# A change to a kernel

A Trainium2 kernel in raw Bass. Each change is traced through the code before it is run; then its result is given, and at the end why.

## The inputs

From the reference program:

~~~python
D_MODEL = 1024
BATCH = 1
SEQ = 1024
DEPTH = 2
DEC_BATCH = 8
DEC_SEQ = 4
PAST_LEN = 2048
PAGE_SIZE = 128
N_EVEN = (DEPTH + 1) // 2
N_ODD = DEPTH // 2
W_CONV = D_MODEL // 2
CONV_WIDTH = 31
N_HEADS = 8
HEAD_DIM = 64
KV_HEADS = 2
GROUP = N_HEADS // KV_HEADS
W_ATTN = N_HEADS * HEAD_DIM
KV_W = 2 * KV_HEADS * HEAD_DIM
CMP_STRIDE = 16
CMP_BLOCK = 2 * CMP_STRIDE
SEL_BLOCK = 64
N_SEL = 16
WINDOW = 512
Q_BLOCK = 128
W_POOL = D_MODEL
POOL_WINDOWS = (2, 4, 8, 16)
N_POOL_GROUPS = 4
POOL_GROUP_W = W_POOL // N_POOL_GROUPS
POOL_MAX = 16
LN_EPS = 1e-5
NEG_INF = -1e30
SEL_FORCE = 1e9
DEEPNORM_ALPHA = (2 * DEPTH) ** 0.25
DEEPNORM_BETA = (8 * DEPTH) ** -0.25
EVEN_SPLITS = (W_CONV, W_CONV, W_CONV, W_ATTN, KV_W, KV_W, KV_W, 3 * N_HEADS, W_ATTN)
E_IN = 3 * W_CONV + 2 * W_ATTN + 3 * KV_W + 3 * N_HEADS
kernel_name = 'hybrid_conv_nsa_pool_decoder_step'
~~~

The reference program's inputs, by name, type and shape:

~~~text
x_prompt: float32 [1, 1024, 1024]
x_sample: float32 [8, 4, 1024]
cache_kv_cmp: float32 [1, 160, 128, 2, 2, 64]
cache_kv_sel: float32 [1, 160, 128, 2, 2, 64]
state_win_kv: float32 [1, 8, 512, 2, 2, 64]
state_conv: float32 [1, 8, 30, 512]
state_pool: float32 [1, 8, 15, 1024]
page_table: int32 [8, 16]
w_in_even: float32 [1, 1024, 3352]
w_cmp: float32 [1, 32, 2, 2, 64]
conv_w: float32 [1, 31, 512]
conv_b: float32 [1, 512]
conv_ln_g: float32 [1, 512]
conv_ln_b: float32 [1, 512]
w_out_even: float32 [1, 1024, 1024]
w_in_odd: float32 [1, 1024, 2048]
w_pool_grp: float32 [1, 4, 256, 256]
pool_scale: float32 [1, 1024]
w_out_odd: float32 [1, 1024, 1024]
ln_g: float32 [2, 1024]
ln_b: float32 [2, 1024]
~~~

## The kernel

This version passes the check below. Parts that the changes do not touch are left out, as marked.

~~~python
from contextlib import ExitStack
import numpy as np
import concourse.bass as bass
from concourse import mybir
F32 = mybir.dt.float32
F32R = mybir.dt.float32r
BF16 = mybir.dt.bfloat16
I32 = mybir.dt.int32
ALU = mybir.AluOpType
ACT = mybir.ActivationFunctionType
AX = mybir.AxisListType.X
P = 128
D = 1024
SEQ = 1024
DB, DS = 8, 4
NSAMP = DB * DS
T = SEQ + NSAMP
CH = T // 3
KT = D // P
NTT = SEQ // P + 1
WC = 512
CW = 31
HD = 64
GROUP = 4
PAST, PAGE = 2048, 128
NPG = PAST // PAGE
CSTR = 16
NCP = SEQ // CSTR - 1
NCS = (PAST + DS) // CSTR - 1
# ... lines 30 to 43 left out
VW = PMAX - 1 + SEQ
VS = PMAX - 1 + DS
# ... lines 46 to 58 left out
def program(nc, x_prompt, x_sample, cache_kv_cmp, cache_kv_sel, state_win_kv, state_conv, state_pool, page_table,
# ... lines 60 to 63 left out
    with ctx:
# ... lines 65 to 67 left out
        def at(name, shape, dt, off):
            return nc.alloc_sbuf_tensor_at(name, shape, dt, offset=base + off)
# ... lines 70 to 74 left out
        PS = ctx.enter_context(nc.psum_tensor("PS", [P, 8, 512], F32))
# ... lines 76 to 83 left out
        Y = at("Y", [P, 4, T], F32, 147936)
# ... lines 85 to 104 left out
        ident = const("ident", [P, P])
# ... lines 106 to 108 left out
        ULAST_AT = cur[0]
# ... lines 110 to 118 left out
        VC = at("VC", [64, P], F32, ULAST_AT)
# ... lines 120 to 153 left out
        TM = at("TM", [P, NTT, 768], F32, 164832)
# ... lines 155 to 232 left out
        s_rowt, s_rowc, s_rowst, s_winst, s_tap0 = sems("s_rowt", "s_rowc", "s_rowst", "s_winst", "s_tap0")
# ... lines 234 to 238 left out
        def low(eng, m):
# ... lines 240 to 243 left out
        def pool_program(po):
# ... lines 245 to 259 left out
            def gather(n):
# ... lines 261 to 293 left out
        def act_program(act):
# ... lines 295 to 356 left out
            def square(n):
# ... lines 358 to 361 left out
                act.activation(SQ[:, n % NSQ, :], Y[:, i, c * CH:c * CH + CH], ACT.Square).then_inc(s_sq, 1)
            def deviation(c):
                act.wait_ge(s_sqr, 4 * c + 4)
                act.activation(RSTD[:, c, :], PS[:, LN_BANK[1][c], 0:CH], ACT.Sqrt, bias=EPSC[:, :]).then_inc(s_stdc, 1)
# ... lines 366 to 379 left out
            for m in range(NM + 1):
# ... lines 381 to 394 left out
                elif m == 20:
                    act.wait_ge(s_ut, 1)
                    act.activation(UROW[0:CW - 1, 0, :], PS[0:CW - 1, 6, :], ACT.Copy).then_inc(s_ue, 1)
                    act.activation(UROW[:, 1, :], PS[0:NSAMP, 7, :], ACT.Copy).then_inc(s_ue, 1)
                elif m == 21:
                    act.wait_ge(s_vct, 1)
                    act.activation(VC[0:NCP, :], PS[0:NCP, 6, 0:P], ACT.Copy).then_inc(s_vc, 1)
                elif m == 23:
                    act.wait_ge(s_gt, 1)
                    act.activation(GTOK[:, 0:8, :], PS[:, 7, 0:192].rearrange("p (t g) -> p t g", g=24), ACT.Copy)
                    act.activation(GTOK[0:NSAMP, 8, :], PS[0:NSAMP, 7, 192:216], ACT.Copy).then_inc(s_gtok, 1)
# ... lines 406 to 424 left out
            act.activation(TM[0:NSAMP, 8, 384:768], PS[0:NSAMP, 7, 0:384], ACT.Copy).then_inc(s_tma, 1)
            act_late(act)
        def dve_program(v):
# ... lines 428 to 469 left out
            def compress_half(p, x, w):
# ... lines 471 to 477 left out
                rows = PS[:, 6 + x, :].rearrange("p (b n) -> p b n", b=4)[:, :, w:w + NCS]
# ... lines 479 to 484 left out
            def compress_prompt():
                v.wait_ge(s_ev, 2 + M_KV + 2)
                for x in range(2):
# ... lines 488 to 494 left out
                    v.tensor_tensor(KCT[:, x, 0:NCP], AB[:, 0:NCP], AB[:, 65:128], ALU.add).then_inc(s_kct, 1)
# ... lines 496 to 514 left out
            TAPS = [(pair, t, i) for pair in range(2) for t in range(1, CW) for i in (2 * pair, 2 * pair + 1)]
            done = [0]
            def taps(n):
                for c in range(done[0], min(done[0] + n, len(TAPS))):
                    pair, t, i = TAPS[c]
# ... lines 520 to 550 left out
            for c in range(3):
                v.wait_ge(s_mean, c + 1)
                cols = slice(c * CH, c * CH + CH)
# ... lines 554 to 556 left out
            for c in range(3):
                cols = slice(c * CH, c * CH + CH)
                v.wait_ge(s_stdc, c + 1)
                link(v.reciprocal(RSTD[:, c, :], RSTD[:, c, :]))
                for i in range(4):
                    v.tensor_tensor(Y[:, i, cols], Y[:, i, cols], RSTD[:, c, :], ALU.mult).then_inc(s_yn, 1)
# ... lines 563 to 566 left out
        def pe_program(pe):
            pe.wait_ge(s_const, 1)
            def turn_small():
# ... lines 570 to 574 left out
                pe.transpose(PS[:, 7, 200:208], PSR[:, :], ident[0:8, 0:8]).then_inc(s_small, 1)
# ... lines 576 to 607 left out
            def first(c, kks):
# ... lines 609 to 633 left out
            first(2, range(KT)).then_inc(s_mm, 1)
# ... lines 635 to 703 left out
            pe.transpose(PS[0:NCP, 6, 0:P], KCT[:, 1, 0:NCP], ident[:, :]).then_inc(s_vct, 1)
# ... lines 705 to 720 left out
            for n in range(5):
# ... lines 722 to 725 left out
                else:
                    if n == 3:
                        pe.wait_ge(s_stdc, 2)
                    for t in range(2):
                        for a in range(2):
                            ins = pe.transpose(PS[:, 3 + n, (2 * t + a) * P:(2 * t + a) * P + P], KV[:, 3 + 2 * a, tok(2 * n + t)],
                                               ident[:, :])
                ins.then_inc(s_tmt, 1)
            pe_late(pe)
        (s_sc, s_nm, s_exp, s_rc, s_scl, s_tpt, s_pted, s_ptea, s_pv, s_om, s_oh, s_ol) = sems(
# ... lines 736 to 743 stand in the diff
        CMPB, SELBR, WINB = 0, 1, 2
        UNITS = [(qt, gp, br) for qt in (3, 2, 1, 0, 4, 5, 6, 7) for gp in range(2) for br in (SELBR, WINB, CMPB)]
        NP = 2 * len(UNITS)
        NO = 2 * (SEQ // P)
        QBD = at("QBD", [P, DB, 32], F32, 122496)
        SE = at("SE", [P, 64], F32, 125568)
        GR = STAT[:, 36:42].rearrange("p (a c) -> p a c", a=2)
        TCOL = SE[:, 6:7]
        C4 = SE[:, 7:11]
        NM4 = SE[:, 11:15]
        WM4 = SE[:, 15:19]
        EMX, ENM, EDN, ERC = (SE[:, 27 + 4 * i:31 + 4 * i] for i in range(4))
# ... lines 756 to 762 stand in the diff
        RG = at("RG", [P, NFREE, NFREE], F32, 192480)
        RE = at("RE", [P, NFREE, NFREE], F32, 196096)
        RING = at("RING", [P, 2, 4, 1024], F32, 126720)
        KTS = [at(f"KTS{i}", [P, 512], F32, o) for i, o in enumerate((114048, 116096, 101376, 103424))]
        SS = at("SS", [P, PAST + NSAMP], F32, 192480)
        SW = at("SW", [P, WIN + NSAMP], F32, 200800)
# ... lines 769 to 774 stand in the diff
                return PTS[:, n:n + k, :] if n < 8 else TM[:, n - 8:n - 8 + k, 256:384]
            return PTW[:, n - 16:n - 16 + k, :] if n < 18 else TM[:, 8, P * (n - 18):P * (n - 18 + k)].rearrange("p (j r) -> p j r", j=k)
        def window(b):
            return TM[:, 4 * (b % 2):4 * (b % 2) + 4, 0:256]
        (s_qbd, s_gr, s_wc0, s_wc1, s_cnm, s_cex, s_pcn, s_rank, s_snm, s_eex, s_ern, s_esc, s_pvb,
# ... lines 780 to 785 left out
        def key_tiles(u):
            qt, _, br = UNITS[u]
            return {SELBR: list(range(qt + 1)), WINB: list(range(max(0, qt - 4), qt + 1)), CMPB: [0]}[br]
        def nkeys(u):
            return NCP if UNITS[u][2] == CMPB else P * len(key_tiles(u))
# ... lines 791 to 797 stand in the diff
            if br == CMPB:
                return mask_cmp[:, 56 - 8 * qt:56 - 8 * qt + NCP]
            if br == WINB and qt >= 4:
                return MASKW[:, :]
            return MASKC[:, SEQ - n:SEQ]
        NB = 4
        row_bank, row_waits, holder, nxt = [], [], {}, 0
        for j in range(2 * NP):
            n = banks_each(j // 4)
            nxt = (nxt + n - 1) // n * n % NB
            row_waits.append(max(holder.get(nxt + i, -1) for i in range(n)))
            row_bank.append(nxt)
            for i in range(n):
# ... lines 811 to 942 stand in the diff
                return s_cex, 2
            return s_xe, filled[x] - (filled[x] > filled[("csc",)])
        def scores_of(p, h):
            u, b0 = p // 2, row_bank[2 * p + h]
# ... lines 947 to 954 stand in the diff
            return slice(64 * pair, 64 * pair + 64)
# ... lines 956 to 974 stand in the diff
                    pe.wait_ge(*emptied(BANK7[filled[x] - 2]))
            def sample(x):
                if x[0] == "csc":
                    pe.wait_ge(s_qbd, 1)
                    pe.wait_ge(s_kcts, 1)
# ... lines 980 to 996 left out
                elif x[0] == "kt":
                    _, b, i = x
# ... lines 999 to 1019 left out
                elif x[0] == "pt":
                    _, a, i = x
# ... lines 1022 to 1031 left out
                elif x[0] == "pv":
                    _, a, part = x
# ... lines 1034 to 1040 left out
                    four = range(4 * a, 4 * a + 4)
# ... lines 1042 to 1064 left out
                    ins.then_inc(s_pvb if part == PV_PARTS - 1 else s_pvq, 1)
                elif x[0] == "ot":
                    bank7_free(x)
                    pe.transpose(PS[:, 7, 0:P], OS[:, x[1], :], ident[:, :]).then_inc(s_xf, 1)
            pe.wait_ge(s_ev, 2 + NM + 1)
            values_from = next(p for p in range(NP) if max(row_bank[2 * p:2 * p + 2]) + banks_each(p // 2) > 3)
            for ev in order["PE"]:
                if ev == ("S", values_from):
                    values_copied(pe)
                if ev[0] == "S":
                    p = ev[1]
                    u = p // 2
                    qt, gp, br = UNITS[u]
                    g = 2 * gp + p % 2
                    k0, nk = P * key_tiles(u)[0], nkeys(u)
                    for b in range(0, nk, 512):
                        w = min(512, nk - b)
# ... lines 1082 to 1127 stand in the diff
                    act.wait_ge(s_cnm, 1)
                    for a in range(2):
                        act.activation(PC[:, a, 0:NCS], PS[:, 7, a * P:a * P + NCS], ACT.Exp, bias=ENM[:, a:a + 1], scale=SCALE,
                                       accum_out=EDN[:, a:a + 1]).then_inc(s_cex, 1)
                elif x[0] == "sexp":
                    _, a, k = x
                    act.wait_ge(s_snm, a + 1)
                    half = (PAST + NSAMP) // 2
                    t, i, total = ((SS[:, 0:half], 2, EDN[:, 2:3]), (SS[:, half:], 2, EDN2[:, :]), (SW[:, :], 3, EDN[:, 3:4]))[k]
                    act.activation(t, t, ACT.Exp, bias=ENM[:, i:i + 1], scale=-1.0, accum_out=total).then_inc(s_eex, 1)
                elif x[0] == "take" and x[1][0] in ("pct", "kt", "pt"):
                    x = x[1]
                    act.wait_ge(s_xf, bank7_filled(x))
                    if x[0] == "pct":
                        ins = copy(PTC[:, :, :], PS[:, 7, 0:2 * P].rearrange("p (a r) -> p a r", a=2))
                    elif x[0] == "kt":
                        act.wait_ge(s_rank, 2)
                        ins = copy(KTS[x[1] % 4][:, :], PS[:, 7, :])
                    elif x[2] < 4:
                        ins = copy(turned(4 * x[2], 4), PS[:, 7, :].rearrange("p (j r) -> p j r", j=4))
                    elif x[2] == 4:
# ... lines 1149 to 1161 stand in the diff
                    act_out_weights(act, 0, (ev[1],))
                else:
                    sample(ev)
        def dve_attention(v, link):
            def recip(p):
                c = stat(p, 0)
                d = DEN[:, c:c + 2]
                v.wait_ge(s_exp, 2 * p + 2)
                if UNITS[p // 2][2] == CMPB:
                    link(v.tensor_scalar(d, d, 1e-30, None, ALU.max))
                v.reciprocal(RCP[:, c:c + 2], d).then_inc(s_rc, 1)
            def lowest(out, in0, mask, acc):
                return v.tensor_tensor_reduce(out=out, in0=in0, in1=mask, scale=-SCALE, scalar=1e27, op0=ALU.add, op1=ALU.min,
                                              accum_out=acc)
            def sample(x):
                if x[0] == "cmax":
                    v.wait_ge(s_xf, filled[("csc",)])
# ... lines 1179 to 1188 left out
                elif x == ("take", ("gs",)):
                    v.wait_ge(s_gr, 32)
                    link(v.memset(M32[:, :, :], 0.0))
                    v.wait_ge(s_xf, filled[("gs",)])
# ... lines 1193 to 1199 left out
                elif x[0] == "rank":
                    _, a, n = x
# ... lines 1202 to 1219 left out
                elif x[0] == "low":
                    a = x[1]
                    v.wait_ge(*emptied(("new", a)))
# ... lines 1223 to 1228 left out
                elif x[0] == "take":
# ... lines 1230 to 1241 left out
                    elif x[0] == "scw":
# ... lines 1243 to 1245 left out
                        lowest(SW[r, 0:WIN], PS[r, 7, :], MASKC[r, 0:WIN], LOW[r, 5:6]).then_inc(s_xe, 1)
                    elif x[0] == "new":
                        lowest(SS[:, PAST:], PS[:, 7, 0:NSAMP], NEWM[:, a, :], LOW[:, 4:5])
                        lowest(SW[:, WIN:], PS[:, 7, NSAMP:2 * NSAMP], NEWM[:, a, :], LOW[:, 6:7]).then_inc(s_xe, 1)
                    else:
                        for h in range(2):
                            hb = HD * h
                            o = BG[hb:hb + HD, :, SEQ + 16 * a:SEQ + 16 * a + 16].rearrange("p g (b t) -> p b g t", t=DS)
                            src = PS[hb:hb + HD, 7, 0:P].rearrange("p (b h g t) -> p b h g t", b=4, h=2, g=GROUP)[:, :, h]
                            ins = v.tensor_tensor(o, src, o, ALU.mult)
                        ins.then_inc(s_xe, 1)
            v.wait_ge(s_masks, 1)
# ... lines 1258 to 1273 stand in the diff
                    i = ev[1]
                    v.wait_ge(s_ah, i + 1)
                    v.tensor_tensor(XL[:, i, :], Y[:, i, :], XHf[:, i, :], ALU.subtract).then_inc(s_al, 1)
                elif ev[0] == "queries":
                    dve_queries(v, link)
                elif ev[0] == "wol":
                    v.wait_ge(s_pvq, PV_PARTS)
# ... lines 1281 to 1285 left out
            v.wait_ge(s_om, NO)
# ... lines 1287 to 1308 left out
        def pool_attention(po, link):
            def gather(a, q):
# ... lines 1311 to 1316 left out
            for ev in order["POOL"]:
                if ev[0] == "C":
# ... lines 1319 to 1321 left out
                    qt, gp, br = UNITS[u]
                    po.wait_ge(s_rc, p + 1)
                    for h in range(2):
                        c = (GROUP * h + 2 * gp + p % 2) * 3 + br
                        x = probs(u, 2 * (p % 2) + h, 0, nkeys(u))
                        po.tensor_scalar(x, x, RCP[:, stat(p, h):stat(p, h) + 1], GTOK[:, qt, c:c + 1], ALU.mult, ALU.mult)\
                            .then_inc(s_scl, 1)
                elif ev[0] == "sscale":
                    _, a, i = ev
                    x = (SS, SW)[i]
                    po.wait_ge(s_ern, a + 1)
                    po.wait_ge(s_scl, 2 * scaled_pairs)
# ... lines 1334 to 1338 left out
                elif ev[0] == "gather":
                    _, a, q = ev
                    if q >= 4:
                        po.wait_ge(s_pvq, 5 * a + q - 2)
                    elif q >= 2:
                        po.wait_ge(s_xf, bank7_filled(("kt", 4 * a + 3, q - 2)))
# ... lines 1345 to 1349 left out
                elif ev[0] == "cast":
# ... lines 1351 to 1353 left out
                    po.tensor_copy(XH[:, i, :], Y[:, i, :]).then_inc(s_ah, 1)
                elif ev[0] == "wol":
                    po.wait_ge(s_pvq, PV_PARTS)
# ... lines 1357 to 1360 left out
        def sp_windows_again(sp):
            for a in range(2):
                sp.wait_ge(s_xf, bank7_filled(("kt", 4 * a + 1, 4)))
# ... lines 1364 to 1369 left out
        def dve_queries(v, link):
            v.wait_ge(s_tmt, 5)
            link(v.memset(QBD[:, :, :], 0.0))
            for h in range(2):
                hb = HD * h
# ... lines 1375 to 1377 left out
        def dve_prep(v, link):
# ... lines 1379 to 1384 left out
            new = NEWM[:, :, :].rearrange("p a (b t) -> p (a b) t", t=DS)
            link(v.tensor_tensor(new, new, NM4.unsqueeze(1).to_broadcast([P, 2 * DB, DS]), ALU.add))
        (s_prep,) = sems("s_prep")
        def pool_prep(po, link):
# ... lines 1389 to 1391 left out
            new = NEWM[:, :, :].rearrange("p a (b t) -> p a b t", t=DS)
# ... lines 1393 to 1406 left out
        def dve_join(v):
            def low(tt):
# ... lines 1409 to 1423 left out
        R = [at("R0", [P, 3, D], F32, 134144), at("R1", [P, 3, D], F32, 139520)]
# ... lines 1425 to 1428 left out
        OUT = dict(zip(names, sems(*[f"s_o_{n}" for n in names])))
        LEFT = dict(xs=3, wor0=48, wor1=48, wor2=48, wor3=48, woh=KT, wol=KT // 2, gb=32, xr0=16 * 5, xr1=16 * 4, y=NTT + 1, res=NTT, var=NTT, std=NTT,
                    aff=NTT, xt=0, xh=0, xl=0, st0=48, st1=48, st2=48)
        def wait_out(eng, layer, name, value):
            eng.wait_ge(OUT[name], value + (LEFT[name] if layer else 0))
        def wait_wol(eng, layer, kk):
            if layer:
                wait_out(eng, 1, "wol", kk + 1)
            else:
                eng.wait_ge(OUT[("wol", "wod")[kk % 2]], kk // 2 + 1)
# ... lines 1439 to 1443 left out
        def sp_out_loads(sp, layer):
            s = OUT
            def rows():
# ... lines 1447 to 1450 left out
            if layer == 0:
# ... lines 1452 to 1462 left out
                for kk in range(4, KT):
                    if kk >= 6:
                        wait_wol(sp, 0, kk - 4)
                    else:
                        wait_out(sp, 0, "woh", kk - 3)
                    for h in range(2):
                        r0 = WC + (GROUP * h + kk - 4) * HD
                        sp.dma_start(raw_out(0, kk)[HD * h:HD * h + HD, :], W_OUT[0][r0:r0 + HD, :]).then_inc(s[f"wor{kk % 4}"], 16)
# ... lines 1471 to 1486 left out
        def sp_out_tiles(sp, layer):
            s = OUT
            for tt, tile in enumerate(TILES):
# ... lines 1490 to 1494 left out
                sp.dma_start(RES_OUT[layer](tile), R[layer][0:n, tt % 3, :]).then_inc(s[f"st{tt % 3}"], 16)
# ... lines 1496 to 1502 left out
        def act_out_weights(act, layer, kks=range(KT)):
            s = OUT
            for kk in kks:
# ... lines 1506 to 1509 left out
                act.activation(WOH[:, kk, :], raw_out(layer, kk), ACT.Copy).then_inc(s["woh"], 1)
        def dve_out_weight(v, kk):
            wait_out(v, 0, "woh", kk + 1)
# ... lines 1513 to 1516 left out
        def pool_out_samples(po, layer):
            po.wait_ge(*((s_ml, KT) if layer else (s_ol, NTT)))
            po.memset(XS[:, :, 0:NSAMP].bitcast(F32), 0.0).then_inc(OUT["xs"], 1)
            for i, x in enumerate((XH, XL)):
                po.tensor_copy(XS[:, :, NSAMP * (i + 1):NSAMP * (i + 2)], x[:, :, SEQ:T]).then_inc(OUT["xs"], 1)
        def pool_out_weight(po, layer, kk):
            wait_out(po, layer, "woh", kk + 1)
            if layer and kk:
                po.wait_ge(s_ml, kk)
            po.tensor_tensor(WOL[:, kk, :], raw_out(layer, kk), WOH[:, kk, :].bitcast(F32), ALU.subtract).then_inc(OUT["wol"], 1)
# ... lines 1527 to 1568 left out
        def pe_out(pe, layer):
            s = OUT
            def turn(tt):
                n = ntok(TILES[tt])
                wait_out(pe, layer, "aff", tt + 1)
                if tt >= 2:
                    wait_out(pe, layer, "xl", 2 * (tt - 1))
                for hf in range(2):
                    for j in range(4):
                        ins = pe.transpose(PS[:, 4 + 2 * (tt % 2) + hf, j * P:j * P + n],
                                           R[layer][0:n, tt % 3, (4 * hf + j) * P:(4 * hf + j + 1) * P], ident[0:n, 0:n])
                    ins.then_inc(s["xt"], 1)
# ... lines 1581 to 1613 left out
        def dve_out(v, link, layer):
            s = OUT
            def low(tt):
# ... lines 1617 to 1623 left out
            for tt in range(NTT):
# ... lines 1625 to 1634 left out
                if tt == NTT - 1:
                    for hf in range(2):
                        half = slice(512 * hf, 512 * hf + 512)
# ... lines 1638 to 1689 left out
        V = at("V", [P, KT, VW + DB * VS], F32, 67584)
# ... lines 1691 to 1972 left out
        def _(sp):
            sp_program(sp)
        @block.gpsimd
        def _(po):
            pool_program(po)
        @block.scalar
        def _(act):
            act_program(act)
        @block.vector
        def _(v):
            dve_program(v)
        @block.tensor
        def _(pe):
# ... lines 1986 to 1992 left out
def kernel(**inputs):
# ... lines 1994 to 1997 left out
    for name in _INS:
        a = np.ascontiguousarray(inputs[name])
        arrays["in_" + name] = a
        args.append(nc.dram_tensor("in_" + name, a.shape, mybir.dt.from_np(a.dtype), kind="ExternalInput").ap())
    for i, shape in enumerate(_OUTS):
        args.append(nc.dram_tensor(f"out_{i}", shape, F32, kind="ExternalOutput").ap())
# ... lines 2004 to 2006 left out
~~~

## The check

Each version is built for the chip and then run in the instruction-level simulator with its race detector on. The run must end, and the outputs must be finite and agree with the reference within bounds. A version can fail by a data race, a semaphore race, a deadlock, NaN or inf, wrong values, a read of memory that it has not written, or a refusal by the build. The simulator fills memory that was never written with NaN and refuses most reads of bytes that still belong to an earlier tile.

## Change 1, to the kernel above

~~~diff
--- before.py
+++ after.py
@@ -736,8 +736,8 @@
             "s_sc", "s_nm", "s_exp", "s_rc", "s_scl", "s_tpt", "s_pted", "s_ptea", "s_pv", "s_om", "s_oh", "s_ol")
         PRS = at("PRS", [P, GROUP, SEQ], F32, 16896)
         PRW = at("PRW", [P, GROUP, WIN + P], F32, 50688)
-        PRC = at("PRC", [P, GROUP, 64], F32, 60928)
-        PT = [at(f"PT{i}", [P, 512], F32, o) for i, o in enumerate((61952, 64000, 123520))]
+        PRC = [at(f"PRC{x}", [P, 64], F32, o) for x, o in enumerate((67072, 67328, 126112, 126368))]
+        PT = [at("PT0", [P, 2, 512], F32, 60928), at("PT1", [P, 2, 14624], F32, 65024)]
         MASKC = at("MASKC", [P, SEQ], BF16, 202976)
         MASKW = at("MASKW", [P, WIN + P], BF16, 205024)
         NMX, DEN, RCP = (STAT[:, 12 * i:12 * i + 12] for i in range(3))
@@ -756,7 +756,6 @@
         EDN2 = SE[:, 44:45]
         TI = at("TI", [P, 8], I32, 125824)
         NEWM = at("NEWM", [P, 2, NSAMP], F32, 125856)
-        PTN = at("PTN", [NSAMP, 2, P], F32, 66048)
         LOW = at("LOW", [P, 8], F32, 126624)
         GSM = at("GSM", [P, P], F32, 192480)
         LT = at("LT", [P, NFREE, NFREE], F32, 114048)
@@ -769,6 +768,7 @@
         PTS = at("PTS", [P, 8, P], F32, 159488)
         PTW = at("PTW", [P, 2, P], F32, 163584)
         M128, PC, PTC, OS = (TM[:, 2 * i:2 * i + 2, 512:640] for i in range(4))
+        PTN = TM[0:NSAMP, 8, 256:768].rearrange("p (j r) -> p j r", j=2)[:, :, 0:P]
         M32, CNT, SCR = (TM[:, 2 * i:2 * i + 2, 256:288] for i in range(3))
         def turned(n, k):
             if n < 16:
@@ -791,7 +791,9 @@
         def banks_each(u):
             return -(-nkeys(u) // 512)
         def probs(u, x, k0, n):
-            return {SELBR: PRS, WINB: PRW, CMPB: PRC}[UNITS[u][2]][:, x, k0:k0 + n]
+            if UNITS[u][2] == CMPB:
+                return PRC[x][:, k0:k0 + n]
+            return {SELBR: PRS, WINB: PRW}[UNITS[u][2]][:, x, k0:k0 + n]
         def mask_of(u):
             qt, _, br = UNITS[u]
             n = nkeys(u)
@@ -811,132 +813,177 @@
                 holder[nxt + i] = j
             nxt = (nxt + n) % NB
         TURNS = [(u, i) for u in range(len(UNITS)) for i in range(len(key_tiles(u)))]
-        unit_last_turn = {u: t for t, (u, i) in enumerate(TURNS)}
+        PAIRED = []
+        for q in range(0, len(UNITS), 3):
+            ts = [t for t, (u, i) in enumerate(TURNS) if q <= u < q + 3]
+            PAIRED += [ts[k:k + 2] for k in range(0, len(ts), 2)]
+        last_turn = {TURNS[t][0]: k for k, ts in enumerate(PAIRED) for t in ts}
         PV_PARTS = 6
-        todo = {e: {} for e in ("PE", "DVE", "ACT", "POOL")}
-        def step(engine, kind, what, ns, *after):
-            todo[engine].setdefault(kind, []).append((what, ns, [x for x in after if x]))
+        PE_END, SOON, FREED = 210, 140, 60
+        BY_ROWS, WHOLE, BY_QUARTERS, BY_HALVES = "64 rows", "128 by 128", "32 columns", "64 columns"
+        SWITCH, NEAR = 150, 150
+        SCALE_NS = {63: 430, 128: 446, 256: 670, 384: 712, 512: 945, 640: 874, 768: 978, 896: 1087, 1024: 1194}
+        todo, about = {e: {} for e in ("PE", "DVE", "ACT", "POOL")}, {}
+        def step(engine, kind, what, ns, *after, mode=None):
+            todo[engine].setdefault(kind, []).append(what)
+            about[what] = (engine, kind, ns, [x for x in after if x], mode)
+        def turn(kind, what, blocks, after, copied):
+            step("PE", kind, what, 62 * blocks, *after, mode=BY_ROWS)
+            step("ACT", "P", ("ACT", what), 120 + 60 * blocks, (what, PE_END), *copied)
+            step("DVE", "P", ("DVE", what), 130 + 70 * blocks, (what, PE_END), *copied)
         for p in range(NP):
             u, n = p // 2, nkeys(p // 2)
-            step("PE", "S", ("S", p), 120 + 1.8 * n, *{("E", w // 2, w % 2) for w in row_waits[2 * p:2 * p + 2] if w >= 0})
+            step("PE", "S", ("S", p), max(10 + 1.67 * n, 160), *{(("M", w // 2, w % 2), SOON) for w in row_waits[2 * p:2 * p + 2] if w >= 0},
+                 mode=BY_ROWS)
             for h in range(2):
-                step("DVE", "M", ("M", p, h), 110 + 1.06 * n, ("S", p))
-                step("ACT", "E", ("E", p, h), 250 + 0.84 * n, ("M", p, h), ("T", unit_last_turn[u - 3]) if u >= 3 else None)
-            step("DVE", "R", ("R", p), 170 if UNITS[u][2] != CMPB else 450, ("E", p, 1))
-            step("POOL", "C", ("C", p), 660 + 1.7 * n, ("R", p))
-        for t, (u, i) in enumerate(TURNS):
-            step("PE", "T", ("T", t), 520, ("C", 2 * u), ("C", 2 * u + 1), ("P", t - 2) if t >= 2 else None)
-            step("PE", "V", ("V", t), 550, ("P", t), ("O", u // 3 - 1) if u % 3 == 0 and i == 0 and u else None)
+                step("DVE", "M", ("M", p, h), 120 + 1.05 * n, (("S", p), PE_END), (("T", last_turn[u - 3]), FREED) if u >= 3 else None)
+                step("ACT", "E", ("E", p, h), 280 + 0.84 * n, (("M", p, h), 195))
+            step("DVE", "R", ("R", p), 165 if UNITS[u][2] != CMPB else 460, (("E", p, 1), SOON))
+            step("POOL", "C", ("C", p), 2 * SCALE_NS[n] - 60, (("R", p), 100))
+        for k, ts in enumerate(PAIRED):
+            u = TURNS[ts[-1]][0]
+            turn("T", ("T", k), 4 * len(ts), ((("C", 2 * u), 160), (("C", 2 * u + 1), 160)), ((("V", k - 2), FREED),) if k >= 2 else ())
+            fresh = TURNS[ts[0]][1] == 0 and TURNS[ts[0]][0] % 3 == 0
+            step("PE", "V", ("V", k), 420 * len(ts), (("ACT", ("T", k)), SOON), (("DVE", ("T", k)), SOON),
+                 (("O", u // 3 - 1), SOON) if fresh and k else None, mode=BY_HALVES)
         for n in range(NO):
-            step("DVE", "O", ("O", n), 420, ("V", unit_last_turn[3 * n + 2]))
+            step("DVE", "O", ("O", n), 420, (("V", last_turn[3 * n + 2]), PE_END))
         step("DVE", "Q", ("queries",), 1800)
         for i in range(4):
-            step("POOL", "A", ("cast", i), 1030)
-            step("DVE", "H", ("H", i), 1250, ("cast", i))
-        RANK_LAG = 1000
+            step("POOL", "A", ("cast", i), 1290)
+            step("DVE", "H", ("H", i), 1690, (("cast", i), 100))
         BANK7 = []
         bank7 = [None]
-        def fill(x, ns, *after):
-            step("PE", "X", x, ns, bank7[0], *after)
+        def fill(x, ns, *after, mode=BY_QUARTERS):
+            step("PE", "X", x, ns, bank7[0], *after, mode=mode)
             if x[0] != "pv" or x[2] == PV_PARTS - 1:
                 BANK7.append(x)
         def take(engine, x, ns, *after):
-            step(engine, "X", ("take", x), ns, x, *after)
-            bank7[0] = ("take", x)
-        fill(("csc",), 1200, ("queries",))
-        step("DVE", "X", ("cmax",), 800, ("csc",))
-        step("ACT", "X", ("cexp",), 750, ("cmax",))
-        bank7[0] = ("cexp",)
-        step("DVE", "X", ("cnorm",), 800, ("cexp",))
-        fill(("gs",), 800, ("cnorm",))
-        take("DVE", ("gs",), 1400)
-        fill(("pct",), 400, ("take", ("gs",)))
-        take("ACT", ("pct",), 450)
+            step(engine, "X", ("take", x), ns, (x, PE_END), *after)
+            bank7[0] = (("take", x), SOON)
+        def copied(x):
+            return (("ACT", x), SOON), (("DVE", x), SOON)
+        fill(("csc",), 430, (("queries",), SOON))
+        step("DVE", "X", ("cmax",), 900, (("csc",), PE_END))
+        step("ACT", "X", ("cexp",), 750, (("cmax",), 100))
+        bank7[0] = (("cexp",), SOON)
+        step("DVE", "X", ("cnorm",), 900, (("cexp",), 100))
+        fill(("gs",), 440, (("cnorm",), SOON), mode=WHOLE)
+        take("DVE", ("gs",), 1500)
+        fill(("pct",), 220, (("take", ("gs",)), SOON), mode=WHOLE)
+        take("ACT", ("pct",), 380)
         step("POOL", "X", ("gather", 0, 0), 5000)
         step("POOL", "X", ("prep",), 3300)
-        step("POOL", "X", ("gather", 0, 1), 5000, ("H", 3))
-        step("DVE", "X", ("prep2",), 1000, ("prep",))
+        step("POOL", "X", ("gather", 0, 1), 5000, (("H", 3), 100))
+        step("DVE", "X", ("prep2",), 1100, (("prep",), 130))
         for a in range(2):
             for n in range(6):
-                step("DVE", "X", ("rank", a, n), 1050 if n < 5 else 450, ("prep",),
-                     ("late", ("rank", a, n - 1) if n else ("rank", 0, 5), RANK_LAG) if a or n else None)
+                step("DVE", "X", ("rank", a, n), 1090 if n < 5 else 700, (("prep",), 130))
         for a in range(2):
             four = range(4 * a, 4 * a + 4)
             def key_tile(b, i):
-                fill(("kt", b, i), 520, ("late", ("gather", a, i), 7500) if i < 4 else ("late", ("kt", four[1], 4), 6000) if b in four[2:]
-                     else ("late", ("pv", 0, 3), 6000) if a else None)
-                take("ACT", ("kt", b, i), 600, ("rank", 1, 5))
+                fill(("kt", b, i), 438, (("gather", a, i), 7500) if i < 4 else (("kt", four[1], 4), 6000) if b in four[2:]
+                     else (("pv", 0, 3), 6000) if a else None, mode=WHOLE)
+                take("ACT", ("kt", b, i), 600, (("rank", 1, 5), 130))
             def window_scores(pair):
                 for b in four[2 * pair:2 * pair + 2]:
                     key_tile(b, 4)
-                fill(("scw", a, pair), 1000)
-                take("DVE", ("scw", a, pair), 920)
+                fill(("scw", a, pair), 860)
+                take("DVE", ("scw", a, pair), 1000)
             window_scores(0)
             for i in range(4):
                 for b in four:
                     key_tile(b, i)
                 if i < 2:
-                    step("POOL", "X", ("gather", a, i + 2), 5000, ("kt", four[3], i))
-                fill(("sc", a, i), 1100)
-                take("DVE", ("sc", a, i), 770)
+                    step("POOL", "X", ("gather", a, i + 2), 5000, (("kt", four[3], i), 260))
+                fill(("sc", a, i), 860)
+                take("DVE", ("sc", a, i), 700)
                 if i == 2:
                     window_scores(1)
-            fill(("new", a), 500)
-            take("DVE", ("new", a), 550)
-            step("DVE", "X", ("low", a), 330)
+            fill(("new", a), 200)
+            take("DVE", ("new", a), 500)
+            step("DVE", "X", ("low", a), 330, (("take", ("new", a)), 0))
             for k in range(3):
-                step("ACT", "X", ("sexp", a, k), 1100 if k < 2 else 920, ("low", a))
-            step("DVE", "X", ("srec", a), 400, ("sexp", a, 2))
+                step("ACT", "X", ("sexp", a, k), 1162 if k < 2 else 920, (("low", a), 100))
+            step("DVE", "X", ("srec", a), 420, (("sexp", a, 2), 150))
             for k in range(2):
-                step("POOL", "X", ("sscale", a, k), 810 if k else 2080, ("srec", a))
+                step("POOL", "X", ("sscale", a, k), 810 if k else 2080, (("srec", a), 100))
             for i in range(6):
-                fill(("pt", a, i), 550 if i < 5 else 250, ("sscale", a, i // 4))
-                take("ACT", ("pt", a, i), 600)
+                fill(("pt", a, i), 438 if i < 5 else 220, (("sscale", a, i // 4), 160), mode=WHOLE)
+                take("ACT", ("pt", a, i), 600 if i < 5 else 370)
             for k in range(PV_PARTS):
-                fill(("pv", a, k), (2000, 1080, 1080, 600, 1080, 1080)[k],
-                     ("late", ("gather", a, k), 7500) if k > 3 else ("late", ("pv", a, 0), 6000) if k == 3 else None)
+                fill(("pv", a, k), (1700, 880, 880, 450, 880, 880)[k],
+                     (("gather", a, k), 7500) if k > 3 else (("pv", a, 0), 6000) if k == 3 else None)
                 bank7[0] = None
                 if k in (1, 2):
-                    step("POOL", "X", ("gather", a, 3 + k), 5000, ("pv", a, k))
+                    step("POOL", "X", ("gather", a, 3 + k), 5000, (("pv", a, k), 260))
                 if k in (4, 5) and a == 0:
-                    step("POOL", "X", ("gather", 1, k - 4), 5000, ("pv", a, k))
-            take("DVE", ("pv", a, PV_PARTS - 1), 250)
-            fill(("ot", a), 200)
+                    step("POOL", "X", ("gather", 1, k - 4), 5000, (("pv", a, k), 260))
+            take("DVE", ("pv", a, PV_PARTS - 1), 300)
+            fill(("ot", a), 110, mode=WHOLE)
             take("DVE", ("ot", a), 450)
         for kk in range(4):
-            step("ACT", "W", ("woh", kk), 1060, ("S", NP - 1), ("late", ("pv", 1, 4 if kk > 1 else 0), 6000))
-            step("DVE" if kk % 2 else "POOL", "W", ("wol", kk), 1100 if kk % 2 else 2700, ("woh", kk))
+            step("ACT", "W", ("woh", kk), 1060, (("S", NP - 1), 100), (("pv", 1, 4 if kk > 1 else 0), 6000))
+            step("DVE" if kk % 2 else "POOL", "W", ("wol", kk), 1330 if kk % 2 else 2730, (("woh", kk), 100))
         for tt in range(2):
-            step("PE", "Y", ("Y", tt), 5200, ("wol", 3), ("wol", 2), ("E", NP - 1, 1))
-        URGENT = {"PE": "SXTVY", "DVE": "PRMOQHXW", "ACT": "PXEW", "POOL": "CXAW"}
-        HANDOVER = 130
+            step("PE", "Y", ("Y", tt), 5540, (("wol", 3), SOON), (("wol", 2), 160), (("M", NP - 1, 1), SOON), mode=WHOLE)
+        behind = {x: [] for x in about}
+        for x, (_, _, _, after, _) in about.items():
+            for y, lag in after:
+                behind[y].append((x, lag))
+        for e in todo:
+            for kind in todo[e]:
+                for x, y in zip(todo[e][kind], todo[e][kind][1:]):
+                    if kind != "P":
+                        behind[x].append((y, 0))
+        remains, ready = {}, [x for x in about if not behind[x]]
+        missing = {x: len(behind[x]) for x in about}
+        ahead = {x: [] for x in about}
+        for x in about:
+            for y, _ in behind[x]:
+                ahead[y].append(x)
+        while ready:
+            x = ready.pop()
+            remains[x] = about[x][2] + max([0] + [lag + remains[y] for y, lag in behind[x]])
+            for y in ahead[x]:
+                missing[y] -= 1
+                if not missing[y]:
+                    ready.append(y)
+        assert len(remains) == len(about)
+        PREFER = {("ACT", "P"): 70000, ("ACT", "W"): -68000, ("ACT", "X"): 8000, ("DVE", "H"): -99000, ("DVE", "M"):
+                  21000, ("DVE", "P"): 26000, ("DVE", "R"): -43000, ("PE", "S"): -19000, ("PE", "T"): 9000, ("PE",
+                  "V"): 2000, ("PE", "X"): -18000, ("PE", "Y"): -18000, ("POOL", "C"): -4000, ("POOL", "W"): -22000,
+                  ("POOL", "X"): 1000}
         order = {e: [] for e in todo}
-        now, end, copies, copier = dict.fromkeys(todo, 0), {}, {"DVE": [], "ACT": []}, []
-        while any(todo[e][k] for e in todo for k in todo[e]) or copies["DVE"] or copies["ACT"]:
+        now, end, turned_last, pe_mode = dict.fromkeys(todo, 0), {}, [None], WHOLE
+        while any(todo[e][k] for e in todo for k in todo[e]):
             first = None
             for e in todo:
-                for rank, kind in enumerate(URGENT[e]):
-                    if kind == "P":
-                        if not copies[e]:
-                            continue
-                        t = copies[e][0]
-                        what, ns, after = ("P", t), 690 if e == "DVE" else 600, [("T", t)] + ([("V", t - 3)] if t >= 3 else [])
-                    elif todo[e].get(kind):
-                        what, ns, after = todo[e][kind][0]
-                    else:
-                        continue
-                    if all((x[1] if x[0] == "late" else x) in end for x in after):
-                        begin = max([now[e]] + [end[x[1]] + x[2] if x[0] == "late" else end[x] + HANDOVER for x in after])
-                        if first is None or (begin, rank if e == first[2] else -1) < first[:2]:
-                            first = (begin, rank, e, kind, what, ns)
-            begin, _, e, kind, what, ns = first
-            now[e] = end[what] = begin + ns
-            order[e].append(what)
-            (copies[e] if kind == "P" else todo[e][kind]).pop(0)
-            if kind == "T":
-                free = {c: max(now[c], end[what]) + ns * (1 + len(copies[c])) for c, ns in (("DVE", 690), ("ACT", 600))}
-                copier.append(min(("ACT", "DVE"), key=free.get))
-                copies[copier[-1]].append(what[1])
+                may = []
+                for kind, line in todo[e].items():
+                    for x in line[:1] if kind != "P" else [y for y in line if y[1] == turned_last[0]]:
+                        _, _, ns, after, mode = about[x]
+                        after = list(after)
+                        if e == "PE" and kind in "TK" and turned_last[0]:
+                            after += copied(turned_last[0])
+                        if all(y in end for y, _ in after):
+                            begin = max([now[e] + (SWITCH if mode != pe_mode and e == "PE" else 0)] + [end[y] + lag for y, lag in after])
+                            may.append((begin, remains[x] + PREFER.get((e, kind), 0), kind, x))
+                if not may:
+                    continue
+                soonest = min(may)[0]
+                begin, _, kind, x = max([m for m in may if m[0] <= soonest + NEAR], key=lambda m: m[1] - m[0])
+                if first is None or soonest < first[0]:
+                    first = (soonest, begin, e, kind, x)
+            _, begin, e, kind, x = first
+            now[e] = end[x] = begin + about[x][2]
+            order[e].append(x)
+            todo[e][kind].remove(x)
+            if e == "PE":
+                pe_mode = about[x][4]
+                if kind in "TK":
+                    turned_last[0] = x
+        turn_no = {x: n for n, x in enumerate([x for x in order["PE"] if x[0] == "T"])}
         filled = {x: n + 1 for n, x in enumerate(BANK7)}
         def emptied(x):
             if x == ("csc",):
@@ -947,8 +994,6 @@
             return flat(PS[:, b0:b0 + banks_each(u), :])[:, 0:nkeys(u)]
         def stat(p, h):
             return 2 * (p % 6) + h
-        def evac_count(t):
-            return s_pted if copier[t] == "DVE" else s_ptea, copier[:t + 1].count(copier[t])
         def rows_of(b):
             return slice(32 * (b % 4), 32 * (b % 4) + 32)
         def pair_rows(pair):
@@ -956,19 +1001,32 @@
         def bank7_filled(x):
             return filled[x] - len([y for y in BANK7[:filled[x]] if y[0] == "pv"])
         def pe_attention(pe):
-            def values(t, u, i):
-                qt, gp, br = UNITS[u]
-                pe.wait_ge(*evac_count(t))
-                first = br == SELBR and i == 0
-                if first and u:
-                    pe.wait_ge(s_om, u // 3)
-                kt = key_tiles(u)[i]
-                for h in range(2):
-                    hb = HD * h
-                    v, rows = {SELBR: (TM[:, kt, 384 + hb:384 + hb + HD], P), WINB: (TM[:, kt, 640 + hb:640 + hb + HD], P),
-                               CMPB: (VC[0:NCP, hb:hb + HD], NCP)}[br]
-                    ins = pe.matmul(PS[hb:hb + HD, 6, 256 * gp:256 * gp + 256], v, PT[t % 3][0:rows, 256 * h:256 * h + 256],
-                                    start=first, stop=(br == CMPB))
+            def turn_free(x):
+                if turn_no[x]:
+                    pe.wait_ge(s_ptea, turn_no[x])
+                    pe.wait_ge(s_pted, turn_no[x])
+            def turn_halves(c, rows, x):
+                for a in range(2):
+                    half = slice(64 * a, 64 * a + 64)
+                    ins = pe.transpose(PS[0:rows, 4 + a, c:c + 64], x[half, :], ident[half, half])
+                return ins
+            def values(k):
+                x = ("T", k)
+                pe.wait_ge(s_ptea, turn_no[x] + 1)
+                pe.wait_ge(s_pted, turn_no[x] + 1)
+                for j, t in enumerate(PAIRED[k]):
+                    u, i = TURNS[t]
+                    qt, gp, br = UNITS[u]
+                    first = br == SELBR and i == 0
+                    if first and u:
+                        pe.wait_ge(s_om, u // 3)
+                    kt = key_tiles(u)[i]
+                    for h in range(2):
+                        hb = HD * h
+                        v, rows = {SELBR: (TM[:, kt, 384 + hb:384 + hb + HD], P), WINB: (TM[:, kt, 640 + hb:640 + hb + HD], P),
+                                   CMPB: (VC[0:NCP, hb:hb + HD], NCP)}[br]
+                        ins = pe.matmul(PS[hb:hb + HD, 6, 256 * gp:256 * gp + 256], v, PT[k % 2][0:rows, j, 256 * h:256 * h + 256],
+                                        start=first, stop=(br == CMPB))
                 ins.then_inc(s_pv, 1)
             def bank7_free(x):
                 if filled[x] > 1:
@@ -1082,46 +1140,46 @@
                         for h in range(2):
                             hb, j = HD * h, 2 * p + h
                             if b == 0 and row_waits[j] >= 0:
-                                pe.wait_ge(s_exp, row_waits[j] + 1)
+                                pe.wait_ge(s_nm, row_waits[j] + 1)
                             keys = {SELBR: KV[hb:hb + HD, 2, :], WINB: KV[hb:hb + HD, 4, :], CMPB: KCT[hb:hb + HD, 0, :]}[br]
                             ins = pe.matmul(PS[:, row_bank[j] + b // 512, 0:w], Q[hb:hb + HD, g, tok(qt)],
                                             keys[:, k0 + b:k0 + b + w], start=True, stop=True)
                             if b + w == nk:
                                 ins.then_inc(s_sc, 1)
                 elif ev[0] == "T":
-                    t = ev[1]
-                    u, i = TURNS[t]
-                    pe.wait_ge(s_scl, 4 * u + 4)
-                    cols = NCP if UNITS[u][2] == CMPB else P
-                    if t >= 2:
-                        pe.wait_ge(*evac_count(t - 2))
-                    for h in range(2):
-                        for gl in range(2):
-                            c = 256 * h + P * gl
-                            ins = pe.transpose(PS[0:cols, 4 + t % 2, c:c + P], probs(u, 2 * gl + h, i * P, cols), ident[:, :])
+                    pe.wait_ge(s_scl, 4 * TURNS[PAIRED[ev[1]][-1]][0] + 4)
+                    turn_free(ev)
+                    for j, t in enumerate(PAIRED[ev[1]]):
+                        u, i = TURNS[t]
+                        cols = NCP if UNITS[u][2] == CMPB else P
+                        for h in range(2):
+                            for gl in range(2):
+                                ins = turn_halves(256 * j + 64 * (2 * h + gl), cols, probs(u, 2 * gl + h, i * P, cols))
                     ins.then_inc(s_tpt, 1)
                 elif ev[0] == "V":
-                    values(ev[1], *TURNS[ev[1]])
+                    values(ev[1])
                 elif ev[0] == "Y":
-                    pe.wait_ge(s_exp, 2 * NP)
+                    pe.wait_ge(s_nm, 2 * NP)
                     pe_out_part(pe, 0, ev[1], range(FIRST_KK))
                 else:
                     sample(ev)
-        def evacuate_turn(eng, copy, t, sem):
-            u = TURNS[t][0]
-            eng.wait_ge(s_tpt, t + 1)
-            if t >= 3:
-                eng.wait_ge(s_pv, t - 2)
-            rows = NCP if UNITS[u][2] == CMPB else P
-            copy(PT[t % 3][0:rows, :], PS[0:rows, 4 + t % 2, :]).then_inc(sem, 1)
+        def evacuate_turn(eng, copy, x, a, sem):
+            n = turn_no[x]
+            eng.wait_ge(s_tpt, n + 1)
+            if x[1] >= 2:
+                eng.wait_ge(s_pv, x[1] - 1)
+            u = TURNS[PAIRED[x[1]][0]][0]
+            rows, k = NCP if UNITS[u][2] == CMPB else P, len(PAIRED[x[1]])
+            out = PT[x[1] % 2][0:rows, 0:k, 0:512].rearrange("p t (x a q) -> p t x a q", a=2, q=64)
+            ins = copy(out[:, :, :, a, :], PS[0:rows, 4 + a, 0:256 * k].rearrange("p (t x q) -> p t x q", t=k, q=64))
+            ins.then_inc(sem, 1)
         def act_attention(act):
             copy = lambda o, i: act.activation(o, i, ACT.Copy)
             def exponential(p, h):
                 u, c = p // 2, stat(p, h)
-                if u >= 3 and h == 0:
-                    act.wait_ge(s_tpt, unit_last_turn[u - 3] + 1)
+                x = probs(u, 2 * (p % 2) + h, 0, nkeys(u))
                 act.wait_ge(s_nm, 2 * p + h + 1)
-                act.activation(probs(u, 2 * (p % 2) + h, 0, nkeys(u)), scores_of(p, h), ACT.Exp, bias=NMX[:, c:c + 1],
+                act.activation(x, x, ACT.Exp, bias=NMX[:, c:c + 1],
                                scale=-1.0, accum_out=DEN[:, c:c + 1]).then_inc(s_exp, 1)
             def sample(x):
                 if x[0] == "cexp":
@@ -1149,13 +1207,14 @@
                         for i in range(2):
                             ins = copy(turned(16 + 2 * i, 2), PS[:, 7, 256 * i:256 * i + 256].rearrange("p (j r) -> p j r", j=2))
                     else:
+                        act.wait_ge(s_winst, 16 * (1 + DB))
                         ins = copy(PTN[:, :, :], PS[0:NSAMP, 7, 0:256].rearrange("p (j r) -> p j r", j=2))
                     ins.then_inc(s_xe, 1)
             for ev in order["ACT"]:
                 if ev[0] == "E":
                     exponential(*ev[1:])
-                elif ev[0] == "P":
-                    evacuate_turn(act, copy, ev[1], s_ptea)
+                elif ev[0] == "ACT":
+                    evacuate_turn(act, copy, ev[1], 0, s_ptea)
                 elif ev[0] == "woh":
                     if ev[1] == 0:
                         act.wait_ge(s_sc, 2 * NP)
@@ -1258,16 +1317,20 @@
             for ev in order["DVE"]:
                 if ev[0] == "M":
                     _, p, h = ev
+                    u = p // 2
+                    if u >= 3 and h == 0:
+                        v.wait_ge(s_tpt, turn_no[("T", last_turn[u - 3])] + 1)
                     v.wait_ge(s_sc, 2 * p + h + 1)
-                    lowest(scores_of(p, h), scores_of(p, h), mask_of(p // 2), NMX[:, stat(p, h):stat(p, h) + 1]).then_inc(s_nm, 1)
+                    lowest(probs(u, 2 * (p % 2) + h, 0, nkeys(u)), scores_of(p, h), mask_of(u), NMX[:, stat(p, h):stat(p, h) + 1])\
+                        .then_inc(s_nm, 1)
                 elif ev[0] == "R":
                     recip(ev[1])
-                elif ev[0] == "P":
-                    evacuate_turn(v, v.tensor_copy, ev[1], s_pted)
+                elif ev[0] == "DVE":
+                    evacuate_turn(v, v.tensor_copy, ev[1], 1, s_pted)
                 elif ev[0] == "O":
                     qt, gp, _ = UNITS[3 * ev[1]]
                     o = BG[:, 2 * gp:2 * gp + 2, tok(qt)]
-                    v.wait_ge(s_pv, unit_last_turn[3 * ev[1] + 2] + 1)
+                    v.wait_ge(s_pv, last_turn[3 * ev[1] + 2] + 1)
                     v.tensor_tensor(o, PS[:, 6, 256 * gp:256 * gp + 256].rearrange("p (g t) -> p g t", g=2), o, ALU.mult)\
                         .then_inc(s_om, 1)
                 elif ev[0] == "H":
~~~

### Trace

1. The hunks, in order.
- Addresses: PRC becomes four [P,64] buffers at 67072, 67328, 126112 and 126368. PT becomes two buffers, PT1 being [P,2,14624]. PTN moves into TM tile 8.
- probs picks PRC[x] for CMPB.
- The planner pairs turns (PAIRED), adds weights and lags, and splits each turn's copy over ACT and DVE.
- evac_count goes. turn_free, turn_halves and a per-pair values arrive, touching banks 4, 5 and 6 and s_ptea, s_pted, s_pv.
- S and Y wait on s_nm in place of s_exp. T makes half transposes. E works in place in SBUF.
- The PTN copy waits on s_winst.
- M writes probs and takes the s_tpt wait that E had. O uses last_turn.

2. Addresses. PT0 is 60928 + 4096 = 65024. PT1 has a row pitch of 14624·4 = 58496, so `[0:rows, 0:k, 0:512]` touches 65024..67072 and 123520..125568. The second range is the old third PT slot; QBD ends at 122496 + 1024 = 123520 and SE starts at 125568. The nominal end of PT1, 182016, is within a partition, and the bytes between are never indexed. PRC[0] and PRC[1] fill 67072..67584, exactly up to V. PRC[2] and PRC[3] fill 126112..126624, between the end of NEWM (125856 + 256) and LOW at 126624. No printed buffer live in attention overlaps these.

3. PTN. `TM[0:NSAMP, 8, 256:768]` split by j gives 256..383 and 512..639. turned for n = 18, 19 uses tile 8 columns 0..255. M128, PC, PTC and OS lie in tiles 0..7, and V reads columns 384..511 and 640..767. So the value columns are not overwritten; only PTN's own columns are. Can a store still be reading them? `act.wait_ge(s_winst, 16 * (1 + DB))` = 144 covers the window columns. The row stores of columns 256..383, and the number of s_winst increments, are in lines left out, so neither is judged.

4. Pairing. For qt=3 a triple has 4+4+1 turns: CMPB is alone. For qt=4, 5+5+1: alone. For qt=5, 6+5+1 = 12: the last pair is (WINB, CMPB). evacuate_turn takes rows from the first turn, so 128 rows are copied while the CMPB half wrote only 63. Are rows 63..127 unwritten memory? Bank 4+a columns 256..511 got 128 rows from earlier pairs, such as pair 0 of qt=3, so they hold old finite data. values reads only `PT[k % 2][0:rows, j, ...]` with rows = NCP for CMPB. The garbage rows are not consumed.

5. Layout. turn_halves writes column 256j + 64(2h+gl), at most 448 + 64 = 512, one bank. The copy maps (t, x, q) to 128x + 64a + q, which is 256h + 128gl + 64a + q: the column layout values expects. Source and destination shapes are [rows, k, 4, 64] on both sides. Input `x[half, :]` and `ident[half, half]` start on the same partition, 0 or 64, and the output is fp32 PSUM.

6. Can two row tiles hit one bank? The Trainium skill, on PSUM, says that row tiles may not write the same bank at once. Here a=0 goes only to bank 4 and a=1 only to bank 5. ACT copies bank 4 and DVE bank 5. turn_free waits for s_ptea and s_pted at turn_no, so T(k) starts only after both copies of T(k-1). The bank pair has one owner at a time.

7. Counts. T, V and the copies each run in k order: the planner pops T and V from the head of a list, and a copy is eligible only if its turn is turned_last, while the next T needs both its copies. Thus turn_no[("T",k)] = k. Copy 0 waits s_tpt 1; copy 2 waits s_tpt 3 and s_pv 1, which is V(0), the last reader of PT[0]. V(k) waits both copy counts k+1. O(n) waits s_pv at last_turn + 1, one increment per pair. For T, s_scl ≥ 4u+4 uses the unit of the pair's last turn; two increments per p give exactly that.

8. M's new target. M(p,h) writes probs(u), last read by the transposes of u-3. For u ≥ 3 at h=0, `v.wait_ge(s_tpt, turn_no[...] + 1)` precedes it, and h=1 follows on the same queue. TensorE matmuls complete in program order, as the TensorE page states, so the count covers every transpose of that unit. E waits s_nm 2p+h+1 before reading.

9. Removed E waits: does NMX, DEN or RCP (p%6) get overwritten early? M(6) writes the column of p=0. Its wait on unit 0's last turn follows s_scl ≥ 4, hence C(0), R(0) and E(0). For p=7, the same wait covers p=1. NMX, DEN and RCP are all free. Before p=6 there is no earlier user in attention.

10. Score banks. M is now the only reader. `pe.wait_ge(s_nm, row_waits[j] + 1)` matches s_nm's numbering j = 2p+h. Y waits s_nm 2·NP before taking those banks. No ACT read of score banks remains.

11. Startup: M writes PRS where E did. Both follow s_sc and therefore the PE's earlier work; what ACT last read there is not printed. Can csc reach bank 7 before values_copied? values_from is 1 (p=1 uses banks 2 and 3). In the plan S(0) takes 10 + 1.67·512 = 865, so S(1) can begin at 865, while csc needs queries at 1800 + 140. S(1) is issued first.

12. Planner. SCALE_NS has every nkeys: 63, the multiples of 128 up to 640, then 768, 896, 1024. Every dependency name has a step, including ("gather",a,4) and ("gather",a,5). New waits (copies before T, V(k-2) before copies, T(u-3) before M, M before S) are all edges, so a valid order exists and the static queues follow it. The s_winst wait is the only one outside the plan.

13. Legality. tensor_tensor_reduce has one PSUM input, a BF16 mask in SBUF and an fp32 SBUF output. The copies read PSUM on ACT and DVE, never POOL. Left-out lines that might still name unit_last_turn or a per-turn total cannot be checked.

14. Weighing: the riskiest new access is M writing probs directly, closed by the s_tpt wait of step 8; next is PTN in TM, guarded by s_winst but resting partly on unseen stores. No printed line shows a fault, so the forecast is that the version should pass.

Verdict before the run: it passes the check (chance of passing: 75 in 100).

### Result

The version passed the check. It also gave the right result on a Trainium2 chip.

## Why change 1 passed

A near version deadlocked:

~~~text
DeadlockException: Deadlock detected!
simulate(): machine quiescent with 9 timeline(s) still parked — deadlock:
  The program has branches, so an instruction said to be still to come may never run.
  Core 0: PE is stuck at I-7350 (EventSemaphore, just before kernel.py:1011): s_ptea (Sem175) is 0 and must be >= 1. Nothing found on this core adds to it.
  Core 0: SP is stuck at I-276 (DMACopy, kernel.py:1423): s_xf (Sem193) is 4 and must be >= 5. PE I-7372 (Matmult, kernel.py:1064) would add 1, but comes 21 instructions after I-7350, where PE is stuck; 66 more instructions would add to it.
[cut]
~~~

From that version to this one:

~~~diff
--- before.py
+++ after.py
@@ -1214,5 +1214,5 @@
                 if ev[0] == "E":
                     exponential(*ev[1:])
-                elif ev[0] == "P":
+                elif ev[0] == "ACT":
                     evacuate_turn(act, copy, ev[1], 0, s_ptea)
                 elif ev[0] == "woh":
@@ -1326,5 +1326,5 @@
                 elif ev[0] == "R":
                     recip(ev[1])
-                elif ev[0] == "P":
+                elif ev[0] == "DVE":
                     evacuate_turn(v, v.tensor_copy, ev[1], 1, s_pted)
                 elif ev[0] == "O":
~~~

The break point is the handover of turned tiles. The planner now queues each copy as `("ACT", what)` or `("DVE", what)`, so the code that emits instructions must test those same tags. It does: `elif ev[0] == "ACT":` calls `evacuate_turn` with `s_ptea`, and `elif ev[0] == "DVE":` calls it with `s_pted`.

The near version still tested `"P"`. No event carried that tag, so copies fell to `sample(ev)`. No printed branch there matches them, and no instruction was emitted. The message agrees: `s_ptea` is 0, must be at least 1, and "Nothing found on this core adds to it". PE is likely at `turn_free` for the second T, since the message places the wait just before the transpose. The SP wait on `s_xf` follows, because its increment comes 21 instructions after I-7350. DVE's `s_pted` would have stuck next (not run).

In the passing version each copy increments once, so the wait values of `turn_no[x]` and `turn_no[x] + 1` are met. `v.wait_ge(s_tpt, ...)` in M keeps the new direct write to `probs` behind the last transposes of unit u-3. The deciding rule, that a queued tag must match the dispatch, comes from the code.

The trace in hindsight. The forecast was right. Steps 6 to 10 carried it, closing the copy counts and M's new write. No step compared the queued tags with the dispatch tests: step 12 says "the static queues follow it" without looking at the `ev[0]` branches, exactly where the near version broke.

Step 11 is false in "S(1) can begin at 865": `pe_mode` starts at `WHOLE`, so S(0) begins after `SWITCH` at 150 and ends near 1015. That is still before 1940, so its conclusion stands.

Steps 3, 11 and 13 leaned on left-out lines. The simulator pass settles that `s_winst` reaches its count and that no stale name stopped the build; the chip run gave right values.

To carry over. When a planner's queued event tags are renamed, check that each engine's dispatch tests the new tag; a fall-through that emits nothing leaves the semaphore without its increments.
